# A change to a kernel

A Trainium2 kernel in raw Bass. Each change is traced through the code before it is run; then its result is given, and at the end why.

## The inputs

From the reference program:

~~~python
D_MODEL = 1024
BATCH = 1
SEQ = 512
DEPTH = 2
DEC_BATCH = 8
DEC_SEQ = 1
PAST_LEN = 256
PAGE_SIZE = 128
N_MIXERS = 2
N_HEADS = 16
HEAD_DIM = 64
N_KV = 4
GROUP = N_HEADS // N_KV
Q_DIM = N_HEADS * HEAD_DIM
KV_DIM = N_KV * HEAD_DIM
ROT_DIM = HEAD_DIM // 4
ROPE_THETA = 500000.0
D_FF = 2816
BLOCK = 64
N_SEL = 8
WINDOW = 512
CMP_HIDDEN = 128
FORCE = 1.0e4
N_IDX = 8
IDX_DIM = 64
DSA_TOPK = 256
Q_BLOCK = 128
NSA_COLS = Q_DIM + 6 * KV_DIM + 3 * N_HEADS
DSA_COLS = Q_DIM + 2 * KV_DIM + N_IDX * IDX_DIM + IDX_DIM + N_IDX
RMS_EPS = 1e-6
NEG = -1e30
kernel_name = 'nsa_dsa_macaron_hybrid_step'
_drawn_inputs = setup_inputs
def setup_inputs(seed: int = 0) -> dict:
    key = jax.random.key(seed)
    ks = jax.random.split(key, 20)
    n_a = len(range(0, DEPTH, N_MIXERS))
    n_b = len(range(1, DEPTH, N_MIXERS))
    n_pages = PAST_LEN // PAGE_SIZE
    n_used = DEC_BATCH * n_pages
    n_pool = n_used + n_used // 4
    win_buf = min(WINDOW, PAST_LEN)
    f32 = jnp.float32
    nrm = lambda k, shape, sc: jax.random.normal(k, shape, f32) * sc
    page_table = jax.random.permutation(ks[7], n_pool)[:n_used].reshape(DEC_BATCH, n_pages).astype(jnp.int32)
    return {
        'x_prompt': nrm(ks[0], (BATCH, SEQ, D_MODEL), 1.0),
        'x_sample': nrm(ks[1], (DEC_BATCH, DEC_SEQ, D_MODEL), 1.0),
        'cache_nsa_cmp': nrm(ks[2], (n_a, n_pool, PAGE_SIZE, 2, N_KV, HEAD_DIM), 1.0),
        'cache_nsa_slc': nrm(ks[3], (n_a, n_pool, PAGE_SIZE, 2, N_KV, HEAD_DIM), 1.0),
        'state_nsa_win': nrm(ks[4], (n_a, DEC_BATCH, win_buf, 2, N_KV, HEAD_DIM), 1.0),
        'cache_dsa_kv': nrm(ks[5], (n_b, n_pool, PAGE_SIZE, 2, N_KV, HEAD_DIM), 1.0),
        'cache_dsa_idx': nrm(ks[6], (n_b, n_pool, PAGE_SIZE, IDX_DIM), 1.0),
        'page_table': page_table,
        'norm_g': 1.0 + nrm(ks[8], (DEPTH, 3, D_MODEL), 0.01),
        'w_ffn_in': nrm(ks[9], (DEPTH, 2, D_MODEL, 2 * D_FF), D_MODEL ** -0.5),
        'w_ffn_out': nrm(ks[10], (DEPTH, 2, D_FF, D_MODEL), D_FF ** -0.5),
        'w_nsa_in': nrm(ks[11], (n_a, D_MODEL, NSA_COLS), D_MODEL ** -0.5),
        'w_nsa_out': nrm(ks[12], (n_a, Q_DIM, D_MODEL), Q_DIM ** -0.5),
        'nsa_cmp_pos': nrm(ks[13], (n_a, BLOCK, 2, HEAD_DIM), 0.1),
        'nsa_cmp_w1': nrm(ks[14], (n_a, 2, BLOCK, HEAD_DIM, CMP_HIDDEN), (BLOCK * HEAD_DIM) ** -0.5),
        'nsa_cmp_w2': nrm(ks[15], (n_a, 2, CMP_HIDDEN, HEAD_DIM), CMP_HIDDEN ** -0.5),
        'w_dsa_in': nrm(ks[16], (n_b, D_MODEL, DSA_COLS), D_MODEL ** -0.5),
        'w_dsa_out': nrm(ks[17], (n_b, Q_DIM, D_MODEL), Q_DIM ** -0.5),
        'final_norm_g': 1.0 + nrm(ks[18], (D_MODEL,), 0.01),
    }
def setup_inputs(seed=0):
    import zlib
    import numpy as np
    out = dict(_drawn_inputs(seed))
    spreads = {}
    factors = {}
    for name, (base, spread) in spreads.items():
        noise = np.random.default_rng([zlib.crc32(name.encode()), seed]).standard_normal(out[name].shape)
        drawn = base * np.exp(spread * noise) if base else spread * noise
        out[name] = jnp.asarray(drawn.astype(out[name].dtype))
    for name, factor in factors.items():
        out[name] = (out[name] * factor).astype(out[name].dtype)
    return out
~~~

## The kernel

This version passes the check below. Parts that the changes do not touch are left out, as marked.

~~~python
from contextlib import ExitStack
import concourse.bass as bass
from concourse import mybir
F32 = mybir.dt.float32
FR = mybir.dt.float32r
BF16 = mybir.dt.bfloat16
I32 = mybir.dt.int32
ACT = mybir.ActivationFunctionType
ALU = mybir.AluOpType
AX = mybir.AxisListType
ds = bass.ds
P = 128
D = 1024
KC = D // P
TP = 512
TS = 8
T = TP + TS
# ... lines 18 to 21 left out
HEADS = 16
HD = 64
KV = 4
# ... lines 25 to 28 left out
SCALE = HD ** -0.5
# ... lines 30 to 33 left out
    def __init__(self):
        self.regions = []
        self.total = 0
    def add(self, name, count, src, cols, per=2):
# ... lines 38 to 43 left out
        self.nc, self.sig, self.stream, self.const, self.c_const = nc, sig, Stream(), const, consts
# ... lines 45 to 57 left out
        self.ident, self.causal_f, self.ones, self.cos = views["ident"], views["causal_f"], views["ones"], views["cos"]
        self.sin, self.cadd, self.c01, self.hsel = views["sin"], views["cadd"], views["c01"], views["hsel"]
        self.esel, self.hmask, self.bmask, self.rep = views["esel"], views["hmask"], views["bmask"], views["rep"]
# ... lines 61 to 67 left out
        self.a_lo_done, self.start_loaded, self.turned = sem("a_lo_done"), sem("start_loaded"), sem("turned")
# ... lines 69 to 76 left out
        self.h_hi = self.h_ctx.enter_context(self.nc.sbuf_tensor(f"h_hi_{self.h_n}", [P, KC, LOW + TS], FR, side="right"))
        self.h_lo = self.h_ctx.enter_context(self.nc.sbuf_tensor(f"h_lo_{self.h_n}", [P, KC, T], FR, side="right"))
# ... lines 79 to 83 left out
    for name, at, count, src, cols, per in e.stream.regions:
# ... lines 85 to 97 left out
        turns = (hi - at - k) // per
# ... lines 99 to 122 left out
def warm_up(e, pe, out, count):
    for _ in range(count):
        pe.matmul(out, e.ident_b[:, :], e.causal_b[:, :], start=True, stop=True)
# ... lines 126 to 160 left out
    def __init__(self, e, sb, y_ps, up_ps):
        self.e, self.y_ps, self.up_ps = e, y_ps, up_ps
        self.rows, self.gain_rows = sb("x_rows", [P, NT, D]), sb("gain_rows", [7 * KC, P])
        self.squares, self.sumsq, self.spread = sb("start_squares", [P, D]), sb("start_sumsq", [P, NT]), sb("rs_diag", [P, T])
# ... lines 165 to 272 left out
    def __init__(self, e, sb, gate_ps, up_ps, y_ps, x_base):
        self.e, self.x_base = e, x_base
        self.y, self.rows, self.last_sq = sb("y", [P, KC, T]), sb("y_rows", [P, NT, D]), sb("last_sq", [P, NT * P])
        self.tiles = (gate_ps, up_ps, y_ps[0], y_ps[1], gate_ps)
        self.stat = y_ps[1][:, 1, 0:NT]
        self.n, self.sums, self.scratch = e.norm_n + 1, sums_of(e) + KC - 1, sb("root_of_eps", [P, 1])
# ... lines 279 to 289 left out
        def turn(t, first, last):
            rows = P if t < 4 else TS
            for k in range(first, last):
                pe.wait_ge(e.y_done, k + 1)
                m = pe.transpose(self.tiles[t][0:rows, k // 4, k % 4 * P:(k % 4 + 1) * P], self.y[:, k, t * P:t * P + rows],
                                 e.ident[:, :])
                if k % 4 == 3:
                    m.then_inc(e.row_turned, 1)
# ... lines 298 to 353 left out
    layer, which = n // 2, n % 2
# ... lines 355 to 357 left out
        def src_in(pair, side, at, half=half):
            return w_in[:, :, ds(at(pair * P + (side * DFF + half * FH * P)), P)]
        def src_out(pair, side, at, half=half):
# ... lines 361 to 363 left out
def ffn(e, n, norm, x_base):
# ... lines 365 to 369 left out
    with ExitStack() as ctx:
# ... lines 371 to 384 left out
        block = ctx.enter_context(nc.Block())
        @block.sync
        def _(sp):
            if begin:
                begin.sync(sp)
            load_units(e, sp, in0[0] + 2, min(end + 2, e.stream.total))
            if finish:
                finish.sync(sp)
        @block.gpsimd
        def _(pool):
            if begin:
                begin.gpsimd(pool)
            square_last(e, pool)
            square_sum_pool(e, pool, x_base + KC)
# ... lines 399 to 524 left out
        def _(dve):
            def strip_of(b, q, f, j):
# ... lines 527 to 533 left out
                dst, hi = (a_lo[:, j, :], a_hi[:, j, :]) if isinstance(j, int) else (a_lo[:, ds(j, 1), :], a_hi[:, ds(j, 1), :])
# ... lines 535 to 540 left out
            def x_of(half, u, side, q, i):
# ... lines 542 to 547 left out
                dve.scalar_tensor_tensor(xi, y_ps[side][:, :, 0:TH], 0.5, xi, ALU.mult, ALU.add).then_inc(e.x_done, 1)
# ... lines 549 to 612 left out
class Signal:
    def __init__(self, sem):
        self.sem, self.base = sem, 0
    def wait(self, eng, n):
        eng.wait_ge(self.sem, n + self.base)
class Chain:
    def __init__(self, eng, mark):
        self.eng, self.mark, self.n = eng, mark, 0
# ... lines 621 to 624 left out
def projection_regions(e, name, w, cols, groups):
    view = w.rearrange("(k p) n -> p k n", p=P)
    def src(group, side, at):
# ... lines 628 to 633 left out
def projection(e, name, norm, z, groups, cols, cached):
# ... lines 635 to 638 left out
    with ExitStack() as ctx:
        z_low = ctx.enter_context(nc.sbuf_tensor(f"{name}_z_low", [TS, 512], F32))
        banks = [ctx.enter_context(nc.psum_tensor(f"{name}_z_ps{t}", [P, 512], F32)) for t in range(NT)]
# ... lines 642 to 647 left out
        block = ctx.enter_context(nc.Block())
        @block.sync
        def _(sp):
            cached.load_small(sp)
            for u in range(u0 + 2, u1 + 3):
                load_units(e, sp, u, u + 1)
                for n in cached.turns_of(u - u0):
                    if n < 18:
                        cached.load_page(sp, n - 2)
                if u == u1:
                    for i in range(2):
                        cached.load_w1(sp, i)
        @block.gpsimd
        def _(pool):
            square_last(e, pool)
            pool.memset(e.h_hi[:, :, T:LOW].bitcast(F32), 0.0).then_inc(pads.sem, 1)
            pool.memset(z[:, NT - 1, :], 0.0).then_inc(pads.sem, 1)
            for g in range(groups):
                z_act.wait(pool, g * 3 + 3)
                row = z[0:TS, NT - 1, g * 512:(g + 1) * 512]
                pool.tensor_tensor(row, row, z_low[:, :], ALU.add).then_inc(low_added.sem, 1)
# ... lines 669 to 738 left out
        def in_of(g, t, first=0):
# ... lines 740 to 744 left out
        def _(act):
            def evacuate(g, t):
# ... lines 747 to 757 left out
                act.activation(out_of(g, t), in_of(g, t), ACT.Copy, scale=e.rs_col[:, t:t + 1]).then_inc(z_act.sem, 1)
            build_h_act(e, act, norm)
            def spread(u):
                for n in cached.turns_of(u):
                    if n % 2 == 1:
                        cached.spread(act, n, lambda dst, src: act.activation(dst, src, ACT.Copy))
# ... lines 764 to 787 left out
        def _(dve):
# ... lines 789 to 795 left out
            def spread(u):
                for n in cached.turns_of(u):
                    if n % 2 == 0:
                        cached.spread(dve, n, dve.tensor_copy)
# ... lines 800 to 841 left out
def split_hi4(e, act, base, g, side):
# ... lines 843 to 845 left out
    act.activation(e.w_hi[slot][:, 0:1024], e.w_stage[slot][:, 0:1024], ACT.Copy).then_inc(e.hi_done, 1)
# ... lines 847 to 858 left out
def rope_products(chain, eng, *args):
    v, c4, s4, tc, ts_ = rope_parts(*args)
    chain(eng.tensor_tensor(tc, v[:, :, :, 0:16], c4, ALU.mult))
    chain(eng.tensor_tensor(ts_, v[:, :, :, 0:16], s4, ALU.mult))
def rope_sums(chain, eng, *args):
    v, _, _, tc, ts_ = rope_parts(*args)
    chain(eng.tensor_tensor(v[:, :, :, 0:8], tc[:, :, :, 0:8], ts_[:, :, :, 8:16], ALU.subtract))
    chain(eng.tensor_tensor(v[:, :, :, 8:16], tc[:, :, :, 8:16], ts_[:, :, :, 0:8], ALU.add))
# ... lines 867 to 912 stand in the diff
    return m
def copy_job(job, prompt_ps, sample_ps, copy):
    _, dst, scale = job
    copy(dst[:, 0:TP], prompt_ps[:, :], scale)
    return copy(dst[:, TP:T], sample_ps[:, 0:TS], scale)
# ... lines 918 to 924 stand in the diff
    M = 4 * S
    PT = 2560
    with ExitStack() as ctx:
        def sb(n, shape, dt=F32):
            return ctx.enter_context(nc.sbuf_tensor(f"{name}_{n}", shape, dt))
        def ps(n, shape):
            return ctx.enter_context(nc.psum_tensor(f"{name}_{n}", shape, F32))
        probs = [[sb(f"p{i}{par}", [P, (i + 1) * P]) for par in range(2)] for i in range(4)]
        probs_t = [sb(f"pt{k}", [P, PT]) for k in range(2)]
        neg_max, sums, weight = sb("neg_max", [P, 4, 2]), sb("sums", [P, 4, 2]), sb("weight", [P, 4, 2])
        masked = any(b.bias is None for b in branches)
        diagonal = sb("diagonal", [P, TP]) if masked else None
        s_ps = [ps(f"s_ps{k}", [P, 2, 512]) for k in range(2)]
        t_ps = [ps(f"t_ps{k}", [P, 512]) for k in range(2)]
        o_ps = [ps(f"o_ps{k}", [P, 512]) for k in range(2)]
        s_ready, max_done, p_ready, weight_done, scaled, t_ready, act_copied, dve_copied, pv_done, o_act, o_dve = e.sig(
# ... lines 941 to 946 stand in the diff
        def turns_through(m, par):
            return 6 * (m // 4) + (1, 2, 3 + par, 5 + par)[m % 4]
        def block_at(i, kc, par):
            return kc * P if par == 0 else (i - kc) * P
# ... lines 951 to 958 left out
        def _(sp):
            prefetch(sp)
        def mask_of(b, i):
            if branches[b].bias is None:
                return diagonal[:, TP - (i + 1) * P:TP]
            return branches[b].bias[:, i, 0:(i + 1) * P]
        @block.gpsimd
        def _(pool):
# ... lines 967 to 976 stand in the diff
                    gate = branches[b].gate
                    by = 1.0 if gate is None else gate[0][:, i, 3 * head + gate[1]:3 * head + gate[1] + 1]
                    pool.tensor_scalar(probs[i][par][:, :], probs[i][par][:, :], weight[:, i, par:par + 1], by,
                                       ALU.mult, ALU.mult).then_inc(scaled.sem, 1)
        @block.tensor
        def _(pe):
            def scores(m):
                i, b, p = m % 4, m // 4 % nb, m // (4 * nb)
                width, bank = (i + 1) * P, s_ps[m % 2]
# ... lines 986 to 992 left out
            def turn(m):
                s, i = m // 4, m % 4
                for g, pars in groups_of(i):
                    if 6 * s + g >= 2:
                        if g == 3:
                            act_copied.wait(pe, s + 1)
                        else:
                            dve_copied.wait(pe, 5 * s + (-1, 0, 1, 0, 2, 3)[g])
                    scaled.wait(pe, 2 * m + pars[-1] + 1)
                    for par in pars:
                        at = par * (i + 1) * P if len(pars) == 2 else 0
                        for kc in range(i + 1):
                            to = at + block_at(i, kc, par)
                            mm = pe.transpose(t_ps[g % 2][:, to:to + P], probs[i][par][:, kc * P:(kc + 1) * P], e.ident[:, :])
                    mm.then_inc(t_ready.sem, 1)
            def o_free(s):
                p = s // nb
                if p >= 2:
                    o_act.wait(pe, p - 1)
                    o_dve.wait(pe, p - 1)
            def compressed_values(s):
# ... lines 1014 to 1019 stand in the diff
            def values(s, kc):
                p, b = s // nb, s % nb
                if kc == 0:
                    act_copied.wait(pe, s + 1)
                    dve_copied.wait(pe, 5 * s + 5)
                    if b == 0 and compressed is None:
                        o_free(s)
                for par in range(2):
                    mm = pe.matmul(o_ps[p % 2][par * HD:(par + 1) * HD, kc * P:512],
                                   branches[b].v_of(kc, 2 * (p // 4) + par), moving(s, kc, par),
# ... lines 1030 to 1042 stand in the diff
                    if i == 1 and (s - 1) % nb == 0 and compressed is not None:
                        compressed_values(s - 1)
                    if i == 2:
                        values(s - 1, 0)
                    if i == 3:
# ... lines 1048 to 1056 left out
        def _(act):
            def exp(m):
                i = m % 4
                for par in range(2):
                    max_done.wait(act, 2 * m + par + 1)
                    act.activation(probs[i][par][:, :], probs[i][par][:, :], ACT.Exp, bias=neg_max[:, i, par:par + 1],
                                   scale=-1.0, accum_out=sums[:, i, par:par + 1]).then_inc(p_ready.sem, 1)
            def copy(s):
# ... lines 1065 to 1067 left out
                for par in range(2):
                    ins = act.activation(pt_of(s, 1, par), t_ps[1][:, par * 256:(par + 1) * 256].rearrange("p (k n) -> p k n", n=P),
                                         ACT.Copy)
                ins.then_inc(act_copied.sem, 1)
            def output(p):
                pv_done.wait(act, nb * p + nb)
# ... lines 1074 to 1085 stand in the diff
                    output((s - 1) // nb - 1)
            for p in range((S - 2) // nb, 8):
                output(p)
        @block.vector
        def _(dve):
            def maximum(m):
                i, b = m % 4, m // 4 % nb
# ... lines 1093 to 1104 left out
            def copy(m):
# ... lines 1106 to 1108 left out
                for g, pars in groups_of(i):
                    t_ready.wait(dve, 6 * s + g + 1)
                    if i == 0:
                        dst = bass.AP(probs_t[s % 2], 0, [[PT, P], [2048, 2], [1, P]])
                    else:
                        dst = pt_of(s, i, pars[0])
                    k = len(pars) * (i + 1)
                    dve.tensor_copy(dst, t_ps[g % 2][:, 0:k * P].rearrange("p (k n) -> p k n", n=P)).then_inc(dve_copied.sem, 1)
            def output(p):
                pv_done.wait(dve, nb * p + nb)
# ... lines 1119 to 1124 stand in the diff
                s, i = m // 4, m % 4
                if m < M:
# ... lines 1127 to 1132 stand in the diff
                    copy(m - 1)
                if i == 1 and s >= 2 and (s - 1) % nb == 0:
                    output((s - 1) // nb - 1)
            for p in range((S - 2) // nb, 8):
                output(p)
# ... lines 1138 to 1140 left out
def out_projection(e, name, norm, ot, x_base):
# ... lines 1142 to 1146 left out
    with ExitStack() as ctx:
        ot_hi = ctx.enter_context(nc.sbuf_tensor(f"{name}_ot_hi", [P, KC, T], FR))
        ot_lo = ctx.enter_context(nc.sbuf_tensor(f"{name}_ot_lo", [P, KC, T], FR))
        y_ps = [ctx.enter_context(nc.psum_tensor(f"{name}_y_ps{i}", [P, 2, 512], F32)) for i in range(2)]
        hi_done, lo_done = e.sig("o_hi_done", "o_lo_done")
        block = ctx.enter_context(nc.Block())
        @block.sync
        def _(sp):
            load_units(e, sp, u0 + 2, min(u0 + KC + 2, e.stream.total))
        @block.gpsimd
        def _(pool):
            square_sum_pool(e, pool, x_base)
# ... lines 1159 to 1180 left out
        def _(act):
            for k in range(KC):
                act.activation(ot_hi[:, k, :], ot[:, k, :], ACT.Copy).then_inc(hi_done.sem, 1)
            split_hi(e, act, u0 + 1, 0, KC * P)
            for q in range(1, KC // 2):
                for side in range(2):
                    split_hi(e, act, u0 + side, q, KC * P)
                if ahead:
                    for k in (2 * q - 2, 2 * q - 1):
                        act.wait_ge(e.x_done, x_base + k + 1)
                        h_hi_of(e, act, norm, k)
            split_hi(e, act, u0 + KC, 0, e.cols_of(u0 + KC))
            if ahead:
                act.wait_ge(e.x_done, x_base + KC - 1)
                h_hi_of(e, act, norm, KC - 2)
        @block.vector
        def _(dve):
            for k in range(KC):
                hi_done.wait(dve, k + 1)
                dve.tensor_tensor(ot_lo[:, k, :], ot[:, k, :], ot_hi[:, k, :].bitcast(F32), ALU.subtract).then_inc(lo_done.sem, 1)
# ... lines 1201 to 1225 left out
NB, PB = 41, 8
PAIRS = 32
W1_PAIRS = 8
W1_UNITS = 2 * PAIRS // W1_PAIRS
class Cached:
    def __init__(self, e, kt, w2, pos_rows, pages):
        self.e, self.kt, self.w2, self.pos_rows = e, kt, w2, pos_rows
        self.pages = [pages[:, i, :] for i in range(4)]
        self.w1 = [pages[:, 2 * i:2 * i + 2, :].rearrange("p a n -> p (a n)") for i in range(2)]
        self.w1_in, (self.w1_used,) = e.sig(*[f"cmp_w1_landed{i}" for i in range(4)]), e.sig("cmp_w1_used")
        self.pos_in, self.turned, self.even_done, self.odd_done = e.sig("cmp_pos_landed", "cmp_turned", "cmp_even_done", "cmp_odd_done")
        self.page_in = e.sig(*[f"cmp_page_landed{i}" for i in range(4)])
        self.banks = None
# ... lines 1239 to 1245 left out
    def load_page(self, sp, i):
        e = self.e
        page = sp.value_load(e.table[0:1, i:i + 1], min_val=0, max_val=e.cache_nsa_cmp.shape[1] - 1)
        if i >= 4:
            self.turned.wait(sp, 2 + i - 3)
        sp.dma_start(self.pages[i % 4][:, :], e.cache_nsa_cmp[0, ds(page, 1)].rearrange("o p c k d -> (o p) (c k d)"))\
          .then_inc(self.page_in[i % 4].sem, 16)
    def load_w1(self, sp, u):
        e = self.e
        c, lg = u // (W1_UNITS // 2), u % (W1_UNITS // 2)
        if u < 2:
            self.turned.wait(sp, 2 + 14 + 2 * u)
# ... lines 1258 to 1264 left out
    def bank(self, n):
        return self.banks[n % len(self.banks)]
    def turn(self, pe, n, z=None):
        e, bank = self.e, self.bank(n)
        if n >= len(self.banks):
            self.emptied(pe, n - len(self.banks))
        if n < 2:
            self.pos_in.wait(pe, 48)
            m = pe.transpose(bank[:, 0:64], self.pos_rows[:, n, :, :].rearrange("p a d -> p (a d)"), e.ident[0:64, 0:64])
        elif n < 18:
            i = n - 2
            self.page_in[i % 4].wait(pe, 16 * (i // 4 + 1))
            for j in range(4):
                m = pe.transpose(bank[:, j * P:(j + 1) * P], self.pages[i % 4][:, j * P:(j + 1) * P], e.ident[:, :])
        else:
            col = 1024 + (n - 18) * P
            for t in range(4):
                m = pe.transpose(bank[:, t * P:(t + 1) * P], z[:, t, col:col + P], e.ident[:, :])
        m.then_inc(self.turned.sem, 1)
    def spread(self, eng, n, copy):
        self.turned.wait(eng, n + 1)
        done, bank, kt = (self.odd_done if n % 2 else self.even_done), self.bank(n), self.kt
        for par in range(2):
            for a in range(2):
                rows, to = slice(par * HD, (par + 1) * HD), slice(a * HD, (a + 1) * HD)
                if n < 2:
                    if par != a:
                        continue
                    dst = kt[rows, :, n, :, NB - 1].rearrange("p l k -> p k l")
                    src = bank[rows, a:64:2].unsqueeze(1).to_broadcast([HD, KV, PAIRS])
                elif n < 18:
                    b = PB + 2 * (n - 2)
                    dst = kt[to, :, :, :, b:b + 2].rearrange("p l c k n -> p (c k) n l")[:, par::2, :, :]
                    src = bank[rows, :].rearrange("p (j n l a) -> p j n l a", j=4, n=2, a=2)[:, :, :, :, a]
                else:
                    c, chunk = (n - 18) // 2, (n - 18) % 2
                    dst = kt[to, :, c, 2 * chunk + par, 0:PB].rearrange("p l n -> p n l")
                    src = bank[rows, :].rearrange("p (n l a) -> p n l a", n=PB, a=2)[:, :, :, a]
                ins = copy(dst, src)
        ins.then_inc(done.sem, 1)
def compress(e, z, cached, kc_t, vc_prompt, vc_sample, gates, g_bh, qt_raw, qs_raw, probs, k_cols, stores):
    nc = e.nc
    UNITS = W1_UNITS
    with ExitStack() as ctx:
        def sb(n, shape, dt=F32):
            return ctx.enter_context(nc.sbuf_tensor(f"cmp_{n}", shape, dt))
        def psb(n, shape=(P, 512)):
            return ctx.enter_context(nc.psum_tensor(f"cmp_{n}", list(shape), F32))
# ... lines 1313 to 1320 left out
        t_ps = [psb(f"t_ps{i}") for i in range(4)]
        pre_ps = [psb(f"pre_ps{c}") for c in range(2)]
        k_ps, v_ps = psb("k_ps"), psb("v_ps")
        st_ps, s_ps = t_ps[0:2], t_ps[2]
# ... lines 1325 to 1333 left out
        block = ctx.enter_context(nc.Block())
        @block.sync
        def _(sp):
            for u in range(2, UNITS):
                cached.load_w1(sp, u)
            out = e.nsa_cmp_p[0, 0].rearrange("(t p) c k d -> p t (c k d)", p=P)
            sp.dma_start(out, z[:, 0:4, 1024:1536]).then_inc(e.stored, 16)
            sp.dma_start(e.nsa_cmp_s[0].rearrange("b s c k d -> (b s) (c k d)"), z[0:TS, 4, 1024:1536]).then_inc(e.stored, 16)
            k_rot.wait(sp, 8)
            for dst, src in stores:
                sp.dma_start(dst, src).then_inc(e.stored, 16)
            sp.dma_start(e.nsa_win_s[0, :, 0:255], e.state_nsa_win[0, :, 1:256]).then_inc(e.stored, 16)
            e.stores += 3 + len(stores)
        @block.gpsimd
        def _(pool):
            pool.memset(kc_z[:, :, :], 0.0).then_inc(zeroed.sem, 1)
            chain = Chain(pool, k_rot)
            for col in k_cols:
                rope(chain, pool, z[:, :, col:col + KV * HD], KV, e.cos, e.sin, rope_k[0], rope_k[1])
            raw_act.wait(pool, 4)
            raw_dve.wait(pool, 4)
            spread_queries(Chain(pool, raw_spread), pool, qs_raw, qt_raw)
        @block.scalar
        def _(act):
# ... lines 1358 to 1365 left out
            for j in range(1, 8, 2):
# ... lines 1367 to 1369 left out
                copy_job(raw_jobs[j], t_ps[2], t_ps[3], copy).then_inc(raw_act.sem, 1)
# ... lines 1371 to 1373 left out
            act.activation(probs[:, :, :, :], probs[:, :, :, :], ACT.Exp).then_inc(e_done.sem, 1)
            gelu(1)
        @block.tensor
        def _(pe):
            def raw_job(j):
# ... lines 1379 to 1381 left out
                turn_job(e, pe, raw_jobs[j][0], t_ps[b], t_ps[b + 1]).then_inc(raw_turned.sem, 1)
# ... lines 1383 to 1388 left out
            def keys():
# ... lines 1390 to 1441 left out
        def _(dve):
# ... lines 1443 to 1448 left out
            for j in range(0, 8, 2):
# ... lines 1450 to 1452 left out
                copy_job(raw_jobs[j], t_ps[0], t_ps[1],
                         lambda o, x, s: dve.tensor_scalar(o, x, s, None, ALU.mult)).then_inc(raw_dve.sem, 1)
# ... lines 1455 to 1499 left out
def spread_queries(chain, pool, qs, q):
    chain(pool.memset(qs[:, :], 0.0))
    for c in range(2):
        for par in range(2):
            rows, at = slice(par * HD, (par + 1) * HD), 8 * c + 4 * par
            dst = qs[rows, c * 256:(c + 1) * 256].rearrange("p (b n) -> p b n", b=TS)[:, :, at:at + 4]
# ... lines 1506 to 1511 left out
def sample_loads(e, sp, rows, rows_of, landed, first, last, table=None):
    if first == 0:
        sp.wait_ge(e.stored, 16 * e.stores)
    for i in range(first, last):
# ... lines 1516 to 1520 left out
        src = rows_of(i, page)
        if len(rows[i].shape) == 3:
            src = src.rearrange("p (a s) -> p a s", a=2)
        sp.dma_start(rows[i], src).then_inc(landed[i % 4].sem, 16)
class SampleBranch:
    def __init__(self, rows, landed, kt_new, v_new, gate=None, bias=None):
        self.rows, self.landed, self.kt_new, self.v_new, self.gate, self.bias = rows, landed, kt_new, v_new, gate, bias
def samples(e, name, qs, branches, compressed, o_sample, prefetch=None):
    nc = e.nc
    nb = len(branches)
    R = TS * nb
    KEYS = 257
    with ExitStack() as ctx:
        def sb(n, shape, dt=F32):
            return ctx.enter_context(nc.sbuf_tensor(f"{name}_{n}", shape, dt))
        def psb(n):
            return ctx.enter_context(nc.psum_tensor(f"{name}_{n}", [P, 512], F32))
        kt = [sb(f"kt{g}", [P, 4, 2, KEYS]) for g in range(2)]
        prob, p_new = [sb(f"prob{g}", [P, KEYS]) for g in range(2)], sb("p_new", [P, 2, TS])
        p_t, p_nt = sb("p_t", [P, 512]), sb("p_nt", [TS, 2 * P])
# ... lines 1541 to 1543 left out
        k_ps, s_ps, o_ps = ([psb(f"{n}{i}") for i in range(2)] for n in ("k_ps", "s_ps", "o_ps"))
        t_ps, x_ps = psb("t_ps"), psb("x_ps")
        turned, k_dve, k_act, new_keys, s_ready, step, exp_done, p_ready = e.sig(
            "sample_k_turned", "sample_k_copied_dve", "sample_k_copied_act", "sample_new_keys", "sample_scores",
            "sample_step", "sample_exp_done", "sample_probs")
        p_turned, p_dve, p_act, pv_done, o_dve, o_act, o_turned = e.sig(
# ... lines 1550 to 1552 left out
        block = ctx.enter_context(nc.Block())
# ... lines 1554 to 1564 left out
            def _(sp):
                prefetch(sp)
        @block.gpsimd
        def _(pool):
            for n in range(2 * nb):
                k, g = n // 2, n % 2
                if k > 0:
                    s_ready.wait(pool, n - 1)
                pool.tensor_copy(kt[g][:, :, :, KEYS - 1], branches[k].kt_new[:, :, 4 * g:4 * g + 4].rearrange("p c j -> p j c"))\
                    .then_inc(new_keys.sem, 1)
        @block.tensor
        def _(pe):
            def turn_keys(n):
# ... lines 1578 to 1580 left out
                for half in range(2):
                    i = 2 * b + half
                    branches[k].landed[i % 4].wait(pe, 16 * (i // 4 + 1))
# ... lines 1584 to 1586 left out
                m.then_inc(turned.sem, 1)
# ... lines 1588 to 1604 left out
            def turn_probs(k):
# ... lines 1606 to 1616 left out
                m.then_inc(p_turned.sem, 1)
# ... lines 1618 to 1671 left out
        def copy_keys(eng, n, copy, mark):
            k, b = n // TS, n % TS
            turned.wait(eng, n + 1)
# ... lines 1675 to 1685 left out
        def _(act):
            def copy(dst, src):
                return act.activation(dst, src, ACT.Copy)
            def exp(k, g):
                step.wait(act, steps_to_max(k, g))
                if k > 0:
                    p_turned.wait(act, k)
                act.activation(prob[g][:, :], s_ps[g][:, 0:KEYS], ACT.Exp, bias=neg_max[:, g:g + 1], accum_out=r[:, g:g + 1])\
                   .then_inc(exp_done.sem, 1)
            def copy_probs(k):
                p_turned.wait(act, k + 1)
                if k > 0:
                    pv_done.wait(act, k)
                copy(p_t[:, 256:512], x_ps[:, 256:512]).then_inc(p_act.sem, 1)
# ... lines 1700 to 1716 left out
            pv_done.wait(act, nb)
            copy(o_rows[:, 1, :], o_ps[1][:, 0:256]).then_inc(o_act.sem, 1)
            place(act, copy, 1)
        @block.vector
        def _(dve):
# ... lines 1722 to 1730 left out
            def scale(k):
# ... lines 1732 to 1740 left out
            def copy_probs(k):
                p_turned.wait(dve, k + 1)
                if k > 0:
                    pv_done.wait(dve, k)
                copy(p_t[:, 0:256], t_ps[:, 0:256]).then_inc(p_dve.sem, 1)
# ... lines 1746 to 1774 left out
            pv_done.wait(dve, nb)
            copy(o_rows[:, 0, :], o_ps[0][:, 0:256]).then_inc(o_dve.sem, 1)
# ... lines 1777 to 1787 left out
def nsa(e):
    nc = e.nc
    with ExitStack() as mix:
        def sb(n, shape, dt=F32, ctx=mix):
            return ctx.enter_context(nc.sbuf_tensor(f"nsa_{n}", shape, dt))
        z = sb("z", [P, NT, NSA_COLS])
        gates, kc_t = sb("gates", [P, NT, 3 * HEADS]), sb("kc_t", [P, 2, 40])
        vc_prompt, vc_sample = sb("vc_prompt", [8, 256]), sb("vc_sample", [32, 256])
        g_bh = sb("g_bh", [P, 2, 3])
        k_cols, qs_raw = (1536, 2048), e.sq[:, 0:512]
        stores = []
        for i, (out_p, out_s) in enumerate(((e.nsa_slc_p, e.nsa_slc_s), (e.nsa_win_p, None))):
            v = out_p[0, 0].rearrange("(t p) c k d -> p t (c k d)", p=P)
            stores.append((v, z[:, 0:4, k_cols[i]:k_cols[i] + 512]))
            if out_s is not None:
# ... lines 1803 to 1814 stand in the diff
        qs = sb("qs", [P, 512], ctx=inner)
        early = sb("win_rows", [P, 5, 512], ctx=inner)
        kts = [sb(f"kt{i}", [P, 2, T], ctx=inner) for i in range(2)]
# ... lines 1818 to 1830 stand in the diff
        v_at = lambda i: lambda kc, kv: z[:, kc, k_cols[i] + 256 + kv * HD:k_cols[i] + 256 + (kv + 1) * HD]
        win_rows = [early[:, i, :] for i in range(5)]
        win_rows += [z[:, t, 1536:2560].rearrange("p (a s) -> p a s", a=2)[:, :, 0:256] for t in range(NT)]
        def slc_row(i, page):
            return e.cache_nsa_slc[0, ds(page, 1)].rearrange("o p c k d -> (o p) (c k d)")
        def win_row(i, page):
            return e.state_nsa_win[0, i // 2, (i % 2) * P:(i % 2 + 1) * P].rearrange("p c k d -> p (c k d)")
        def prefetch(sp):
# ... lines 1839 to 1845 stand in the diff
            win_rows += [late[:, i, :] for i in range(6)]
            samples(e, "snsa", qs, [SampleBranch(rows, landed[0], kts[0][:, :, TP:T], z[0:TS, 4, 1792:2048], g_bh[:, :, 1]),
                                    SampleBranch(win_rows, landed[1], kts[1][:, :, TP:T], z[0:TS, 4, 2304:2560], g_bh[:, :, 2])],
                    (qs_raw, kc_t, vc_sample, g_bh[:, :, 0]), ot[:, :, TP:T],
                    lambda sp: sample_loads(e, sp, win_rows, win_row, landed[1], 10, 16))
        inner.close()
        out_projection(e, "nsa", 2, ot, e.x_rows)
# ... lines 1853 to 1859 left out
def dsa_front(e, z, qt, kt, bias, s_s):
    nc = e.nc
    u0, first = e.stream.start("dsa.rest"), e.stream.start("dsa.qi")
# ... lines 1863 to 1872 left out
    with ExitStack() as ctx:
        def sb(n, shape, dt=F32):
            return ctx.enter_context(nc.sbuf_tensor(f"dsa_{n}", shape, dt))
# ... lines 1876 to 1883 left out
        banks = [ctx.enter_context(nc.psum_tensor(f"dsa_z_ps{t}", [P, 512], F32)) for t in range(NT)]
# ... lines 1885 to 1897 left out
        block = ctx.enter_context(nc.Block())
# ... lines 1899 to 1907 left out
        def _(sp):
            load_units(e, sp, u0 + 2, first + 4)
            for i in range(16):
                page = sp.value_load(e.table[0:1, i:i + 1], min_val=0, max_val=e.cache_dsa_idx.shape[1] - 1)
                sp.dma_start(pages[:, i, :], e.cache_dsa_idx[0, ds(page, 1)].rearrange("o p d -> (o p) d")).then_inc(pages_in.sem, 16)
            load_units(e, sp, first + 4, first + UNITS + 2)
            ki_rot.wait(sp, 4)
            sp.dma_start(e.dsa_idx_p[0, 0].rearrange("(t p) d -> p t d", p=P), z[:, 0:4, 2048:2112]).then_inc(e.stored, 16)
            sp.dma_start(e.dsa_idx_s[0].rearrange("b s d -> (b s) d"), z[0:TS, 4, 2048:2112]).then_inc(e.stored, 16)
            k_rot.wait(sp, 8)
            k_rot_dve.wait(sp, 4)
            z_act.wait(sp, evacuated(NT - 1, 3) + 4)
            kv = e.dsa_kv_p[0, 0].rearrange("(t p) c k d -> p t (c k d)", p=P)
            for t in range(4):
                sp.dma_start(kv[:, t, :], z[:, t, 1024:1536]).then_inc(e.stored, 16)
            sp.dma_start(e.dsa_kv_s[0].rearrange("b s c k d -> (b s) (c k d)"), z[0:TS, 4, 1024:1536]).then_inc(e.stored, 16)
            e.stores += 7
        @block.gpsimd
        def _(pool):
# ... lines 1927 to 1951 left out
            pool.tensor_scalar(wi[:, :, :], z[:, :, 2112:2120], IDX_SCALE, None, ALU.mult).then_inc(wi_done.sem, 1)
# ... lines 1953 to 1998 left out
        def _(pe):
# ... lines 2000 to 2041 left out
            def x_free(job):
                (x_act if by_act(job - 1) else x_dve).wait(pe, jobs_of(by_act(job - 1), job - 1))
# ... lines 2044 to 2050 left out
            def turn(job, col, n):
                x_free(job)
                for t in range(4):
                    m = pe.transpose(x0[0:n, t * P:(t + 1) * P], z[:, t, col:col + n], e.ident[:, :])
                m.then_inc(x_turned.sem, 1)
# ... lines 2056 to 2376 left out
        bias_s, qt, kt, bias = sb("bias_s", [TS, 257]), sb("qt", [P, 8, T]), sb("kt", [P, 2, T]), sb("bias", [P, 4, TP], BF16)
# ... lines 2378 to 2393 left out
        ot, inner = sb("ot", [P, 8, T]), mix.enter_context(ExitStack())
# ... lines 2395 to 2424 left out
    rep = np.zeros((P, P), np.float32)
    rep[n, i] = 1
# ... lines 2427 to 2456 left out
        def sig(*names):
            for name in names:
                if name not in signals:
                    signals[name] = Signal(ctx.enter_context(nc.semaphore(name)))
            return [signals[name] for name in names]
# ... lines 2462 to 2482 left out
        e.sq, e.sumsq = sb("sq", [P, T]), sb("sumsq", [P, NT * P])
# ... lines 2484 to 2515 left out
~~~

## The check

Each version is built for the chip and then run in the instruction-level simulator with its race detector on. The run must end, and the outputs must be finite and agree with the reference within bounds. A version can fail by a data race, a semaphore race, a deadlock, NaN or inf, wrong values, a read of memory that it has not written, or a refusal by the build. The simulator fills memory that was never written with NaN and refuses most reads of bytes that still belong to an earlier tile.

## Change 1, to the kernel above

~~~diff
--- before.py
+++ after.py
@@ -867,46 +867,72 @@
 def rope(chain, eng, *args):
     rope_products(chain, eng, *args)
     rope_sums(chain, eng, *args)
-def turn_stage(e, name, jobs, probs, p_t, vc_prompt, v_bd):
-    nc = e.nc
-    with ExitStack() as ctx:
-        ps = [ctx.enter_context(nc.psum_tensor(f"{name}_turn_ps{i}", [P, 512], F32)) for i in range(6)]
-        t_ps, v_ps = (ctx.enter_context(nc.psum_tensor(f"{name}_{n}", [P, 512], F32)) for n in ("ca_t_ps", "ca_v_ps"))
-        turned, read_act, read_dve, p_turned, v_ready = e.sig("qk_turned", "turn_read_act", "turn_read_dve", "ca_turned",
-                                                              "ca_values_spread")
-        block = ctx.enter_context(nc.Block())
-        @block.tensor
-        def _(pe):
-            for i in range(4):
-                m = pe.transpose(t_ps[:, i * P:(i + 1) * P], probs[:, i, :, :].rearrange("p h n -> p (h n)"), e.ident[:, :])
-            m.then_inc(p_turned.sem, 1)
-            pe.matmul(v_ps[:, 0:256], e.rep[0:8, :], vc_prompt[0:8, :], start=True, stop=True).then_inc(v_ready.sem, 1)
-            for i, (src, _, _) in enumerate(jobs):
-                if i >= 3:
-                    (read_act if (i - 3) % 2 else read_dve).wait(pe, (i - 3) // 2 + 1)
-                b = 2 * (i % 3)
-                turn_job(e, pe, src, ps[b], ps[b + 1]).then_inc(turned.sem, 1)
-        @block.scalar
-        def _(act):
-            p_turned.wait(act, 1)
-            act.activation(p_t, t_ps[:, :], ACT.Copy)
-            for i in range(1, len(jobs), 2):
-                turned.wait(act, i + 1)
-                copy_job(jobs[i], ps[2 * (i % 3)], ps[2 * (i % 3) + 1],
-                         lambda o, x, s: act.activation(o, x, ACT.Copy, scale=s)).then_inc(read_act.sem, 1)
-        @block.vector
-        def _(dve):
-            for i in range(0, len(jobs), 2):
-                turned.wait(dve, i + 1)
-                copy_job(jobs[i], ps[2 * (i % 3)], ps[2 * (i % 3) + 1],
-                         lambda o, x, s: dve.tensor_scalar(o, x, s, None, ALU.mult)).then_inc(read_dve.sem, 1)
-            v_ready.wait(dve, 1)
-            for kv in range(KV):
-                dve.tensor_tensor(v_bd[:, 4 * kv:4 * kv + 4, :],
-                                  v_ps[:, kv * HD:(kv + 1) * HD].unsqueeze(1).to_broadcast([P, 4, HD]),
-                                  e.hsel[:, 4 * kv:4 * kv + 4].unsqueeze(2).to_broadcast([P, 4, HD]), ALU.mult)
-    for s, n in ((turned, len(jobs)), (read_act, len(jobs) // 2), (read_dve, (len(jobs) + 1) // 2)):
-        s.base += n
+class Opening:
+    JOBS, FIRST = 9, 3
+    def __init__(self, e, z, k_cols, kts, qt, probs, p_t, vc_prompt, v_bd):
+        self.e, self.z, self.kts, self.qt, self.probs, self.p_t = e, z, kts, qt, probs, p_t
+        self.vc_prompt, self.v_bd = vc_prompt, v_bd
+        self.keys = [[(k_cols[b] + c * P, kts[b][:, c, 0:TP]) for b in range(2)] for c in range(2)]
+        q = [(j * P, qt[:, j, 0:TP]) for j in range(8)]
+        self.first = self.keys[0] + q[0:1]
+        self.later = q[1:4] + self.keys[1] + q[4:8]
+        self.turned, self.read_act, self.read_dve, self.aux_turned, self.spread_done = e.sig(
+            "qk_turned", "turn_read_act", "turn_read_dve", "ca_turned", "ca_values_spread")
+    def bind(self, s_ps, o_ps):
+        self.first_ps = [s_ps[0][:, 0, :], s_ps[0][:, 1, :], s_ps[1][:, 0, :]]
+        self.p_ps, self.job_ps = o_ps
+    def turn(self, pe, col, bank):
+        for t in range(4):
+            m = pe.transpose(bank[:, t * P:(t + 1) * P], self.z[:, t, col:col + P], self.e.ident[:, :])
+        m.then_inc(self.turned.sem, 1)
+    def first_turns(self, pe):
+        for (col, _), bank in zip(self.first, self.first_ps):
+            self.turn(pe, col, bank)
+        self.read_act.wait(pe, 2)
+        self.read_dve.wait(pe, 1)
+    def aux_turns(self, pe):
+        e, z = self.e, self.z
+        for i in range(4):
+            m = pe.transpose(self.p_ps[:, i * P:(i + 1) * P], self.probs[:, i, :, :].rearrange("p h n -> p (h n)"), e.ident[:, :])
+        m.then_inc(self.aux_turned.sem, 1)
+        pe.matmul(self.job_ps[:, 0:256], e.rep[0:8, :], self.vc_prompt[0:8, :], start=True, stop=True)
+        for i, col in enumerate([self.keys[c][b][0] for b in range(2) for c in range(2)] + [j * P for j in range(8)]):
+            m = pe.transpose(self.job_ps[:, 256 + TS * i:256 + TS * (i + 1)], z[0:TS, 4, col:col + P], e.ident[0:TS, 0:TS])
+        m.then_inc(self.aux_turned.sem, 1)
+    def job(self, pe, n):
+        if n == 0:
+            self.spread_done.wait(pe, 1)
+        else:
+            self.read_act.wait(pe, 3 + n)
+        self.turn(pe, self.later[n][0], self.job_ps)
+    def scale_of(self, col):
+        return SCALE if col < HEADS * HD else 1.0
+    def first_copies_act(self, act):
+        for i in (0, 2):
+            self.turned.wait(act, i + 1)
+            col, dst = self.first[i]
+            act.activation(dst, self.first_ps[i], ACT.Copy, scale=self.scale_of(col)).then_inc(self.read_act.sem, 1)
+    def probs_copy(self, act):
+        self.aux_turned.wait(act, 1)
+        act.activation(self.p_t, self.p_ps[:, :], ACT.Copy).then_inc(self.read_act.sem, 1)
+    def job_copy(self, act, n):
+        self.turned.wait(act, self.FIRST + n + 1)
+        col, dst = self.later[n]
+        act.activation(dst, self.job_ps[:, :], ACT.Copy, scale=self.scale_of(col)).then_inc(self.read_act.sem, 1)
+    def first_copy_dve(self, dve):
+        self.turned.wait(dve, 2)
+        dve.tensor_copy(self.first[1][1], self.first_ps[1]).then_inc(self.read_dve.sem, 1)
+    def spread(self, dve):
+        e = self.e
+        self.aux_turned.wait(dve, 2)
+        for kv in range(KV):
+            dve.tensor_tensor(self.v_bd[:, 4 * kv:4 * kv + 4, :],
+                              self.job_ps[:, kv * HD:(kv + 1) * HD].unsqueeze(1).to_broadcast([P, 4, HD]),
+                              e.hsel[:, 4 * kv:4 * kv + 4].unsqueeze(2).to_broadcast([P, 4, HD]), ALU.mult)
+        for b in range(2):
+            dve.tensor_copy(self.kts[b][:, :, TP:T], self.job_ps[:, 256 + 2 * TS * b:256 + 2 * TS * (b + 1)].rearrange("p (c n) -> p c n", c=2))
+        dve.tensor_scalar(self.qt[:, :, TP:T], self.job_ps[:, 256 + 4 * TS:256 + 12 * TS].rearrange("p (j n) -> p j n", j=8),
+                          SCALE, None, ALU.mult).then_inc(self.spread_done.sem, 1)
 def turn_job(e, pe, src, prompt_ps, sample_ps):
     for t in range(NT):
         m = pe.transpose(prompt_ps[:, t * P:(t + 1) * P] if t < NT - 1 else sample_ps[:, 0:P], src(t), e.ident[:, :])
@@ -918,7 +944,7 @@
 class Branch:
     def __init__(self, kt, v_of, bias=None, gate=None):
         self.kt, self.v_of, self.bias, self.gate = kt, v_of, bias, gate
-def attention(e, name, qt, branches, compressed, ot, prefetch, aside=None, prepare=None):
+def attention(e, name, qt, branches, compressed, ot, prefetch, aside=None, prepare=None, opening=None):
     nc = e.nc
     nb = len(branches)
     S = 8 * nb
@@ -941,6 +967,9 @@
             "scores_ready", "max_done", "probs_ready", "weight_done", "probs_scaled", "probs_turned", "act_copied",
             "dve_copied", "pv_done", "o_read_act", "o_read_dve")
         masks_set, = e.sig("masks_set")
+        JOB_AT = 3
+        if opening is not None:
+            opening.bind(s_ps, o_ps)
         block = ctx.enter_context(nc.Block())
         def groups_of(i):
             return ((0, (0, 1)),) if i == 0 else ((1, (0, 1)),) if i == 1 else ((2 * i - 2, (0,)), (2 * i - 1, (1,)))
@@ -967,10 +996,10 @@
             if masked:
                 pool.memset(diagonal[:, 0:TP - P], 0.0).then_inc(masks_set.sem, 1)
                 pool.tensor_copy(diagonal[:, TP - P:TP], e.causal_f[:, :]).then_inc(masks_set.sem, 1)
-            if prepare is not None:
-                prepare(pool)
             for m in range(M):
                 i, b, p = m % 4, m // 4 % nb, m // (4 * nb)
+                if m == 8 and prepare is not None:
+                    prepare(pool)
                 for par in range(2):
                     weight_done.wait(pool, 2 * m + par + 1)
                     head = 8 * (p // 4) + 4 * par + p % 4
@@ -1014,6 +1043,11 @@
                 p = s // nb
                 p_t, v_bd = compressed
                 o_free(s)
+                if p == 0:
+                    opening.read_act.wait(pe, 3)
+                    opening.spread_done.wait(pe, 1)
+                if p == 1:
+                    opening.read_act.wait(pe, 3 + opening.JOBS)
                 for par in range(2):
                     head = 8 * (p // 4) + 4 * par + p % 4
                     pe.matmul(o_ps[p % 2][par * HD:(par + 1) * HD, :], v_bd[:, head, :], p_t, start=True, stop=False)
@@ -1030,13 +1064,22 @@
                                    start=kc == 0 and b == 0 and compressed is None, stop=b == nb - 1 and kc == 2)
                 if kc == 2:
                     mm.then_inc(pv_done.sem, 1)
-            warm_up(e, pe, o_ps[0][:, 0:P], 64)
+            if opening is None:
+                warm_up(e, pe, o_ps[0][:, 0:P], 64)
+            else:
+                opening.first_turns(pe)
             scores(0)
             scores(1)
+            if opening is not None:
+                opening.aux_turns(pe)
             for m in range(M + 1):
                 s, i = m // 4, m % 4
                 if m + 2 < M:
+                    if opening is not None and m + 2 == 4 * nb:
+                        opening.read_act.wait(pe, 3 + 1)
                     scores(m + 2)
+                if opening is not None and 0 <= m - JOB_AT < opening.JOBS:
+                    opening.job(pe, m - JOB_AT)
                 if m >= 1:
                     turn(m - 1)
                 if m >= 5:
@@ -1074,12 +1117,18 @@
                 g = p % 4
                 act.activation(ot[g % 2 * HD:(g % 2 + 1) * HD, 4 * (p // 4) + g // 2, 0:TP], o_ps[p % 2][0:HD, :], ACT.Copy)\
                    .then_inc(o_act.sem, 1)
+            if opening is not None:
+                opening.first_copies_act(act)
             exp(0)
             exp(1)
+            if opening is not None:
+                opening.probs_copy(act)
             for m in range(M + 1):
                 s, i = m // 4, m % 4
                 if m + 2 < M:
                     exp(m + 2)
+                if opening is not None and 0 <= m - JOB_AT < opening.JOBS:
+                    opening.job_copy(act, m - JOB_AT)
                 if i == 2:
                     copy(s)
                 if i == 1 and s >= 2 and (s - 1) % nb == 0:
@@ -1119,6 +1168,8 @@
                 g = p % 4
                 dve.tensor_copy(ot[g % 2 * HD:(g % 2 + 1) * HD, 4 * (p // 4) + 2 + g // 2, 0:TP], o_ps[p % 2][HD:P, :])\
                    .then_inc(o_dve.sem, 1)
+            if opening is not None:
+                opening.first_copy_dve(dve)
             maximum(0)
             maximum(1)
             for m in range(M + 1):
@@ -1127,6 +1178,8 @@
                     weigh(m)
                 if m + 2 < M:
                     maximum(m + 2)
+                if m == 1 and opening is not None:
+                    opening.spread(dve)
                 if aside is not None:
                     aside(dve, m)
                 if m >= 1 and i != 2:
@@ -1803,12 +1856,11 @@
                 stores.append((out_s[0].rearrange("b s c k d -> (b s) (c k d)"), z[0:TS, 4, k_cols[i]:k_cols[i] + 512]))
             else:
                 stores.append((e.nsa_win_s[0, :, 255].rearrange("b c k d -> b (c k d)"), z[0:TS, 4, k_cols[i]:k_cols[i] + 512]))
-        turns = mix.enter_context(ExitStack())
         with ExitStack() as ctx:
             kt, w2 = sb("cmp_kt", [P, PAIRS, 2, KV, NB], ctx=ctx), sb("cmp_w2_rows", [P, 2, HD], ctx=ctx)
             cached = Cached(e, kt, w2, sb("cmp_pos_rows", [64, 2, 2, HD], ctx=ctx), sb("cmp_pages", [P, 4, 512], ctx=ctx))
             projection(e, "nsa", 1, z, 5, NSA_COLS, cached)
-            probs = turns.enter_context(nc.sbuf_tensor("nsa_ca_probs", [P, 4, HEADS, 8], F32, side="right"))
+            probs = e.sumsq[:, 0:TP].rearrange("p (i h n) -> p i h n", i=4, n=8)
             qt_raw = ctx.enter_context(nc.sbuf_tensor("nsa_qt_raw", [P, 8, T], F32, side="right"))
             compress(e, z, cached, kc_t, vc_prompt, vc_sample, gates, g_bh, qt_raw, qs_raw, probs, k_cols, stores)
         ot, inner = sb("ot", [P, 8, T]), mix.enter_context(ExitStack())
@@ -1818,13 +1870,10 @@
         att = inner.enter_context(ExitStack())
         p_t, last_rows = e.rms[:, 0:TP], e.rs[:, 0:512]
         qt, v_bd = sb("qt", [P, 8, T], ctx=att), sb("v_bd", [P, HEADS, HD], ctx=att)
-        jobs = [(lambda t, c=c, i=i: z[:, t, k_cols[i] + c * P:k_cols[i] + (c + 1) * P], kts[i][:, c, :], 1.0)
-                for i in range(2) for c in range(2)]
-        jobs += [(lambda t, j=j: z[:, t, j * P:(j + 1) * P], qt[:, j, :], SCALE) for j in range(8)]
+        opening = Opening(e, z, k_cols, kts, qt, probs, p_t, vc_prompt, v_bd)
         q_spread, = e.sig("sample_q_spread")
-        turn_stage(e, "nsa", jobs, probs, p_t, vc_prompt, v_bd)
-        turns.close()
         def prepare(pool):
+            opening.spread_done.wait(pool, 1)
             spread_queries(Chain(pool, q_spread), pool, qs, qt)
         rows = [z[:, i // 3, i % 3 * 512:(i % 3 + 1) * 512] for i in range(15)] + [last_rows]
         landed = [e.sig(*[f"sample_{n}_landed{i}" for i in range(4)]) for n in ("slc", "win")]
@@ -1839,7 +1888,7 @@
             sample_loads(e, sp, rows, slc_row, landed[0], 0, 16, e.table)
             sample_loads(e, sp, win_rows, win_row, landed[1], 0, 10)
         attention(e, "nsa_att", qt, [Branch(kts[i], v_at(i), None, (gates, 1 + i)) for i in range(2)], (p_t, v_bd), ot, prefetch,
-                  prepare=prepare)
+                  prepare=prepare, opening=opening)
         att.close()
         with ExitStack() as ctx:
             late = sb("win_late", [P, 6, 512], ctx=ctx)
~~~

### Trace

1. Hunks in order.
- `turn_stage` (own block, own PSUM tensors) goes. Class `Opening` comes: 3 first turns, 9 later jobs, signals `turned`, `read_act`, `read_dve`, `aux_turned`, `spread_done`.
- `attention` gains `opening`. `bind` takes `s_ps` and `o_ps`. `JOB_AT = 3`.
- Pool: `prepare(pool)` moves to `m == 8`.
- PE: waits in `compressed_values` and before `scores(8)`. `first_turns`, `aux_turns` and `job` are added, and warm-up is skipped.
- Act: `first_copies_act`, `probs_copy`, `job_copy`. DVE: `first_copy_dve`, `spread`.
- `nsa`: `probs` becomes `e.sumsq[:, 0:TP]` viewed as [P,4,16,8]. The `turn_stage` call and `turns` go. `prepare` waits on `spread_done`.

2. `Opening` counts. `first` = 2 keys + q0 = 3. `later` = q1..q3 (3) + keys[1] (2) + q4..q7 (4) = 9 = `JOBS`. `read_act`: first copies give 1 and 2, `probs_copy` 3, job n gives 4+n, the last 12. Only Act increments it, and ScalarE is strict FIFO. `turned`: 1..3, then job n is 4+n, which matches `FIRST + n + 1`.

3. PSUM for the first turns: `s_ps[0][:,0]`, `s_ps[0][:,1]` and `s_ps[1][:,0]` are three banks. Act reads the first and third, DVE the second. PE waits `read_act` 2 and `read_dve` 1 before `scores(0)` and `scores(1)` rewrite them, so neither collides with any of those reads.

4. `aux_turns`: `o_ps[0]` takes four 128-column transposes of `probs`. `o_ps[1]` takes the matmul in 0:256, then twelve 8-column transposes up to 256+96 = 352, under 512. The `rep` matmul is complete in itself, so the transposes clearing `has_written` bits costs nothing: the Trainium skill's PSUM page says `first_mm` clears bits, not data. Transpose shapes are [8,128] in with an [8,8] identity, giving [128,8]. Legal.

5. Does a bank get reused too early? Job 0 (m=3) waits `spread_done` 1. Job n waits `read_act` 3+n, the copy of job n-1. `compressed_values(0)` runs at m=5 on `o_ps[0]` after `read_act` 3. `compressed_values(2)` (p=1) runs at m=13 and waits 12, the last job copy. Both banks are closed.

6. Do the scores find their queries? p=0 uses q0, copied before `scores(0)`. At m=6, `scores(8)` (p=1) waits `read_act` 4, which is q1. For p=2 (m=14) q2 is job 1, already waited for by job 2 at m=5. `keys[1]` is jobs 3 and 4, needed from p=4 at m=30; job 8 at m=11 has waited for 11. The exact `qt` index is in left-out lines; with `j = p` it holds.

7. Could the engines deadlock? DVE `spread` at m=1 follows `maximum(3)`, which needs `scores(3)`, issued by PE at m=1. PE reaches job 0 only at m=3. Act `job_copy(n)` follows `exp(5+n)`, and PE issues `scores(5+n)` ahead of job n in the same trip. Pool waits `spread_done` at m=8, long after DVE's m=1. The printed lines show no cycle.

8. `probs` in `e.sumsq`: 4*16*8 = 512 of 640 columns, leaving columns 512:640 alone. Act writes it in `compress`, and the attention block begins after that block. Who else uses `e.sumsq` inside `compress` is in left-out lines.

9. The removed block also carried an order: all reads of `z` by the turns ended before the attention block began. Who writes `z` in attention? SP runs `prefetch(sp)`, whose first line is `sample_loads(e, sp, rows, slc_row, landed[0], 0, 16, e.table)`, with `rows = [z[:, i // 3, i % 3 * 512:(i % 3 + 1) * 512] for i in range(15)] + ...`. Row 0 is z[:,0,0:512], row 1 z[:,0,512:1024], row 3 z[:,1,0:512].

10. Which new reads touch these bytes? Q turns read `self.z[:, t, col:col + P]` with col = j*128, so 0..1023 for t=0..3. q0 is read in `first_turns`, q1 at m=3, q7 at m=11. `aux_turns` reads z[0:8,4,0:1024], which rows 12 and 13 overwrite. All of them overlap the DMA destinations.

11. Does a wait hold SP back? `if first == 0: sp.wait_ge(e.stored, 16 * e.stores)` waits only for output stores issued in `compress`. `prefetch` has nothing before `sample_loads`, and the diff adds none. Five lines of the loop in `sample_loads` are left out and unchanged; its arguments include nothing of `Opening`, and `turned` or `read_act` reach the SP queue in no printed line. So DMA 0 may start as soon as the stores are in, while PE is still at m=0..11. The transposes and the DMA write have no order.

12. The second prefetch line reaches keys as well: `win_rows[5..9]` are columns 1536:1792 and 2048:2304 of z. Jobs 3 and 4 read 1664:1792 and 2176:2304 at m=6 and 7. This is the same unordered pair. Values would also be wrong if a DMA lands first: q1..q7 would be turned from cache rows.

13. Weighing: counts, banks and waits among PE, Act, DVE and Pool hold. The fault is SP's prefetch into `z` beside the opening's reads of `z`, unordered on every schedule, so the race detector should report it at the first overlapping pair, ahead of any value comparison. The forecast is a data race on `nsa_z`.

Verdict before the run: it fails with a data race (chance of passing: 5 in 100).

### Result

The version failed with a data race.

~~~text
RaceCondition: Single-core race (core 0)
WRITE(nsa_z) without proper synchronization with prior op READ(nsa_z) which is PE instruction #4059, but this WRITE is only synchronized with PE instructions through #4050. The current op is SDMA packets on HWDGE queue of SP (qSPDynamicHW) engines 0,1,2,3,4,5,6,7,8,9,10,11,12,13,14,15 (#127 on engine 0).
Prior Instruction I-4118 :  PE Matmult out=[dt.float32@nsa_att_s_ps1_set:[[1024, 128], [1, 128]]] in=[dt.float32@const_set:[[1184, 128], [1, 128]], dt.float32@nsa_z_set:[[13040, 128], [1, 128]]] start_tensor_calc=True stop_tensor_calc=True is_transpose=True tile_size=(128, 128) tile_position=(0, 0) 
Current Instruction I-3597 :  SP DMACopy out=[dt.float32@nsa_z_set:[[13040, 128], [1, 512]], R64[SP_bcreg0_lo:SP_bcreg0_hi]] in=[dt.float32@cache_nsa_slc_set:R[SP_tmp_3595][[512, 128], [1, 512]], R64[SP_bcreg0_lo:SP_bcreg0_hi]] queue=qSPDynamicHW mode=Copy oob_is_err=True cce_op=AluOpType.bypass single_packet=False ant_dge_precooked=True  update:S[sample_slc_landed0]+=16
~~~

## Trying a fix

Steps 9 to 12 found this: I-4118 is a q0 transpose of `first_turns` into `nsa_att_s_ps1`, PE #4059; I-3597 is prefetch's DMA into `nsa_z`, ordered only through PE #4050. Waiting for all twelve `turned` counts before either `sample_loads` covers queries, keys and sample columns.

~~~diff
--- before.py
+++ after.py
@@ -1886,4 +1886,5 @@
             return e.state_nsa_win[0, i // 2, (i % 2) * P:(i % 2 + 1) * P].rearrange("p c k d -> p (c k d)")
         def prefetch(sp):
+            opening.turned.wait(sp, opening.FIRST + opening.JOBS)
             sample_loads(e, sp, rows, slc_row, landed[0], 0, 16, e.table)
             sample_loads(e, sp, win_rows, win_row, landed[1], 0, 10)
~~~

Count 12 comes with job 8's last transpose. TensorE completes in program order, so `aux_turns` and all earlier reads are covered. No printed engine wait in attention needs these DMAs, so no cycle appears. Later value reads use 1792:2048 and 2304:2560, outside the loaded ranges. The remaining risk is a second fault: another user of `e.sumsq`, or a query index in a left-out line. The printed counts make both look unlikely. Chance of passing: 86 in 100.

The patched version passed the check.

The run confirms that the reported race is gone and that no other fault shows; the patched version was not run on a chip. The patch cures the fault. It gives up overlap between the opening and the first loads, including those that overwrite no opening read, such as `early` and `last_rows`. The same wait could stand before `prefetch(sp)` in `attention`, under `if opening is not None`, since `opening` is None by default. The forecast's "printed counts" bear on neither `e.sumsq` nor the query index.

## Why change 1 failed

A write that reuses a buffer must be ordered after the last read of the old contents. `turn_stage` had supplied that order: it finished every turn of `z` in its own block before the attention block began.

One count on PE is enough for all the moved reads, because the Trainium skill's TensorE page says matmuls complete in program order. The failing version could give wrong values on a chip too: SP runs independently, and cache rows could land before q1 to q7 are turned (not run).

The trace in hindsight. The forecast was right. Steps 9 to 11 decided it and hold, and the reported pair is of the earliest kind that step 10 names. The recounts of step 2 agree with the code: `read_act` ends at 12, and job 8 falls at m=11. Step 12's overlap is the same fault at the second load, and the patched version's wait covers it. Step 6 rested on an unseen `qt` index and step 8 on unseen users of `e.sumsq`; the patched version drew no complaint about either in the simulator.

To carry over. When a separate block is dissolved and its reads move into a later block, list every queue of that later block which overwrites the same buffer, the DMA prefetch above all, and look for a wait, direct or through other engines' waits, that orders the write after the moved reads.
